# A change to a kernel

A Trainium2 kernel in raw Bass. Each change is traced through the code before it is run; then its result is given, and at the end why.

## The inputs

From the reference program:

~~~python
D_MODEL = 1024
BATCH = 1
SEQ = 256
DEPTH = 2
N_A_LAYERS = DEPTH // 2
N_B_LAYERS = DEPTH - N_A_LAYERS
MLSTM_HEADS = 4
MLSTM_INNER = 2 * D_MODEL
MLSTM_HEAD_DIM = MLSTM_INNER // MLSTM_HEADS
CONV_WIDTH = 4
MLSTM_CHUNK = 128
ATTN_HEADS = 16
ATTN_HEAD_DIM = D_MODEL // ATTN_HEADS
MOBA_BLOCK = 256
MOBA_TOPK = 3
MOBA_QCHUNK = 32
N_EXPERTS = 16
N_GROUPS = 4
EXPERTS_PER_GROUP = N_EXPERTS // N_GROUPS
MOE_TOPK = 2
D_FF_EXPERT = 512
MOE_ROW_BLOCK = 256
DEEPNORM_ALPHA = (2.0 * DEPTH) ** 0.25
DEEPNORM_BETA = (8.0 * DEPTH) ** -0.25
LN_EPS = 1e-5
N_MOD_PER_LAYER = 6
D_FF = 2816
FFN_RESID = 0.5
EPS = 1e-6
GM_WIDTH = 512
GM_GROUPS = 4
GM_GROUP_DIM = GM_WIDTH // GM_GROUPS
GM_CHUNK = 128
MLA_HEADS = 8
MLA_Q_RANK = 384
MLA_KV_RANK = 256
MLA_NOPE = 64
MLA_ROPE = 32
MLA_QK_DIM = MLA_NOPE + MLA_ROPE
MLA_V = 64
MLA_WIDTH = MLA_HEADS * MLA_V
ROPE_THETA = 10000.0
Q_BLOCK = 128
SSD_HEADS = 8
SSD_HEAD_DIM = 64
SSD_INNER = SSD_HEADS * SSD_HEAD_DIM
SSD_GROUPS = 2
def setup_inputs(seed=0):
    out = dict(first_inputs(seed))
    for name, value in second_inputs(seed + 1).items():
        if name != "x":
            out[name + "_2"] = value
    return out
def setup_inputs(seed=0):
    import zlib
    import numpy as np
    out = dict(_drawn_inputs(seed))
    spreads = {}
    factors = {'a_gn_g': 8.0,
     'a_skip': 8.0,
     'gm_v_norm_2': 7.39,
     'mla_q_norm_2': 8.0,
     'mla_kv_norm_2': 5.56,
     'mla_q_gain_2': 8.0,
     'mla_k_gain_2': 8.0,
     'ssd_conv_b_2': 3.019}
    for name, (base, spread) in spreads.items():
        noise = np.random.default_rng([zlib.crc32(name.encode()), seed]).standard_normal(out[name].shape)
        drawn = base * np.exp(spread * noise) if base else spread * noise
        out[name] = __import__('jax').numpy.asarray(drawn.astype(out[name].dtype))
    for name, factor in factors.items():
        out[name] = (out[name] * factor).astype(out[name].dtype)
    return out
~~~

## The kernel

This version passes the check below. Parts that the changes do not touch are left out, as marked.

~~~python
from contextlib import ExitStack
import numpy as np
import concourse.bass as bass
from concourse import mybir
F32 = mybir.dt.float32
F32R = mybir.dt.float32r
I32 = mybir.dt.int32
ALU = mybir.AluOpType
ACT = mybir.ActivationFunctionType
AX = mybir.AxisListType
P = 128
T = 256
TT = T // P
D = 1024
DC = D // P
DEPTH = 2
ALPHA = float(np.float32((2.0 * DEPTH) ** 0.25))
# ... lines 18 to 22 left out
DIC = DI // P
DH = DI // NH
DHC = DH // P
CONV = 4
PAD = CONV - 1
AH = 16
AD = D // AH
NE = 16
# ... lines 31 to 51 left out
O_XBC = O_Z + SI
O_DT = O_XBC + XBC
O_G = O_DT + SH
# ... lines 55 to 61 stand in the diff
HB = 128
SLOTS = 64
PAIRS = NE // 2
PAIR_UNITS = 6
PAIR_LOOP = (1, PAIRS // 2 - 1)
PAIR_STEPS = ("g", "u", "xg0", "xg1", "hT", "S", "d0", "d1")
LAST_STEPS = ("g", "u", "hT", "S", "d0", "d1")
BODY = 4
# ... lines 70 to 76 stand in the diff
    [("conv_w2", 64), ("conv_b2", 16)],
]
SOURCES = {"b_ada": "b_ada", "c": "c", "kvn": "mla_kv_norm_2", "ln_g": "ln_g", "ln_b": "ln_b", "conv_w": "a_conv_w",
# ... lines 80 to 82 left out
class Signal:
    def __init__(self, sem):
        self.sem, self.seen = sem, {}
    def upto(self, who, n=1):
        self.seen[who] = self.seen.get(who, 0) + n
        return self.seen[who]
def build(nc, A, out):
    ctx = ExitStack()
    with ctx:
        def sb(name, shape, dt=F32):
            return ctx.enter_context(nc.sbuf_tensor(name, shape, dt))
        def sem(name):
            return ctx.enter_context(nc.semaphore(name))
        wring = sb("wring", [P, WSLOTS, WCOLS])
        X = sb("X", [P, DC, T])
        H = sb("H", [P, DC, T])
        with nc.sbuf_tensor("H2", [P, DC, T], F32) as H2:
# ... lines 100 to 103 left out
        pcol = sb("pcol", [P, 4, P])
        ident = sb("ident", [P, P])
        ones = sb("ones", [P, P])
        upper = sb("upper", [P, TT, T])
        neg_st = sb("neg_st", [P, TT, T])
        neg_qk = sb("neg_qk", [P, TT, T])
        alibi = sb("alibi", [P, TT, T])
# ... lines 111 to 116 stand in the diff
        wr = sb("wr", [P, DC, NE])
        wif = sb("wif", [P, DIC, 2 * NH])
        bif = sb("bif", [NH, 2])
        brb = sb("brb", [P, NE])
        dtb = sb("dtb", [P, DEPTH, SH])
        alb = sb("alb", [P, DEPTH, SH])
        dsk = sb("dsk", [P, DEPTH, SI // P])
# ... lines 124 to 132 left out
        nrm = sb("nrm", [P, 2, T])
        sm = sb("sm", [P, 540])
        with nc.sbuf_tensor("arena", [P, 18904], F32) as arena:
# ... lines 136 to 151 left out
        bank = [ctx.enter_context(nc.psum_tensor(f"bank{i}", [P, 512], F32)) for i in range(4)]
# ... lines 153 to 163 left out
        col = {}
        for t, rows in enumerate(TABLE):
# ... lines 166 to 169 left out
        def vec(name, i):
            t, r = col[name]
            return pcol[:, t, r + i:r + i + 1]
        def mod(layer, s, which, k):
            i = ((layer * 2 + s) * 3 + which) * DC + k
            return mods[:, i:i + 1]
        def kvmod(which, k):
            i = DEPTH * 6 * DC + which * DC + k
            return mods[:, i:i + 1]
        w_landed = [sem(f"w_landed{i}") for i in range(WSLOTS)]
# ... lines 180 to 186 stand in the diff
        pool_steps = sem("pool_steps")
        act_steps = sem("act_steps")
# ... lines 189 to 191 left out
        h_ready = Signal(sem("h_ready"))
        h2_ready = Signal(sem("h2_ready"))
        x_ready = Signal(sem("x_ready"))
        sum_ready = Signal(sem("sum_ready"))
# ... lines 196 to 199 left out
        pad_cleared = Signal(sem("pad_cleared"))
# ... lines 201 to 215 left out
        h_hi_ready = Signal(sem("h_hi_ready"))
        h_lo_ready = Signal(sem("h_lo_ready"))
# ... lines 218 to 223 stand in the diff
        slots_ready = sem("slots_ready")
        gated_ready = sem("gated_ready")
        over_summed = sem("over_summed")
        flagged = sem("flagged")
        scattered = sem("scattered")
        over_landed, over_filled, over_moved, over_up, over_silu, over_scaled, over_hid, over_down = (
            [sem(f"over_{what}{l}") for l in range(DEPTH)]
            for what in ("landed", "filled", "moved", "up", "silu", "scaled", "hid", "down"))
        down_done = Signal(sem("down_done"))
# ... lines 233 to 259 left out
        def bank_of(name):
            return bank[uses[name] % 4]
        def full(name):
            k = uses[name]
            return bank_full[k % 4], k // 4 + 1
        def drained(name):
            k = uses[name]
            return bank_drained[k % 4], k // 4 + 1
# ... lines 268 to 292 left out
        def raw_tile(phase, q):
            _, tag, k, cols, m = split[phase][1][q]
# ... lines 295 to 298 left out
        first = 0
# ... lines 300 to 308 left out
        xin = view(512, TT, D)
        xm = view(0, DIC, PAD + T)
# ... lines 311 to 373 left out
        def _(pe):
            mm = nc.tensor.matmul
            def fill(name):
                k = len(uses)
                uses[name] = k
                if k >= 4:
                    pe.wait_ge(bank_drained[k % 4], k // 4)
                return bank[k % 4]
            def filled(name, ins):
                ins.then_inc(bank_full[uses[name] % 4], 1)
# ... lines 384 to 400 left out
            def part_product(phase, q, hi, lo, fresh=False):
                first, tiles = split[phase]
                name, _, n, _, _ = tiles[q]
                b = fill(name)
                for i, (w, x) in enumerate(((wt_hi, hi), (wt_lo, hi), (wt_hi, lo))):
                    if i < 2:
                        pe.wait_ge((wt_hi_ready, wt_lo_ready)[i], first + q + 1)
                    w = part_tile(w, phase, q)
                    for k in range(n):
                        if fresh and i != 1:
                            ready = x_lo_ready if i else x_hi_ready
                            pe.wait_ge(ready.sem, ready.upto("pe"))
                        last = mm(b[:, 0:T], w[:, k, :].bitcast(F32R), x[:, k, :].bitcast(F32R),
                                  start=(i + k == 0), stop=(i == 2 and k == n - 1))
                filled(name, last)
            def split_by(phase, q):
                freed[-1] = wt_lo_ready, split[phase][0] + q + 1
            def column_sums(name, src, n, fresh=None, moved=None):
                b = fill(name)
                for k in range(n):
                    if fresh is not None:
                        pe.wait_ge(fresh.sem, fresh.upto("pe"))
                    if moved is not None:
                        pe.wait_ge(*drained(f"{moved}{k}"))
# ... lines 425 to 443 stand in the diff
                for k in range(DC):
                    g = 32 * (k % 4)
                    last = mm(b[g:g + 32, :], cT[:, k, :], w[:, k, :], start=(k < 4), stop=(k >= DC - 4),
                              skip_group_check=True)
                filled(f"ada{n}", last)
                used_by(f"ada{n}")
            def ada_turn(n):
                pe.wait_ge(*drained(f"ada{n}"))
                b = fill(f"adaT{n}")
# ... lines 453 to 463 stand in the diff
                for m in range(4):
                    product(f"w_in{4 * n + m}", w[:, :, m * P:(m + 1) * P], H, h_ready if n + m == 0 else None)
                used_by(f"w_in{4 * n + 3}")
                for a in ADA_IN[n]:
                    ada_unit(a)
                    if a > ADA_FIRST:
                        ada_turn(a - 1)
            ada_turn(ADA_UNITS - 1)
# ... lines 472 to 554 left out
            def layer_norm(tag, y=None):
                column_sums(f"{tag}.mean", X, DC, None if y else sum_ready, y)
                column_sums(f"{tag}.var", SQ, DC, squared)
            def rms_norm(tag):
                column_sums(f"{tag}.ms", SQ, DC, squared)
            def swiglu(tag):
# ... lines 561 to 577 left out
                    last.then_inc(bank_full[k % 4], 1)
                def down(i, j, first=False, final=False):
                    for ready in (w_hi_ready, w_lo_ready):
# ... lines 581 to 586 stand in the diff
                                      skip_group_check=True)
                    last.then_inc(down_done.sem, 1)
                up(0, 0, True)
                turns, rest = divmod(STEPS - 1, BODY)
                for j in range(BODY):
                    up(0, j + 1)
                    down(0, j, first=(j == 0))
# ... lines 594 to 606 left out
            def routing(l):
                b = fill(f"logits{l}")
                for i in range(TT):
                    for k in range(DC):
                        if i == 0:
                            pe.wait_ge(h_ready.sem, h_ready.upto("pe"))
# ... lines 613 to 636 left out
            def moe(l):
                for n in range(2 * TT):
                    pe.wait_ge(*drained(f"ht{l}.{n}"))
                pe.wait_ge(slots_ready, PAIRS * l + 1)
# ... lines 641 to 656 left out
                def done(i, odd, step, ins):
# ... lines 658 to 664 left out
                def pair(i, odd):
                    first, last_pair = (isinstance(i, int) and 2 * i + odd == p for p in (0, PAIRS - 1))
                    for n in range(2):
                        pe.wait_ge(*(drained(names[n]) if first else pair_drained(l, i, odd - 1, f"xg{n}")))
# ... lines 669 to 671 left out
                    if not last_pair:
                        pe.wait_ge(slots_ready, i * 2 + (PAIRS * l + odd + 2))
# ... lines 674 to 679 left out
                    done(i, odd, "hT", last)
                    pe.wait_ge(gated_ready, i * 2 + (PAIRS * l + odd + 1))
                    b = take(i, odd, "S")
                    for j in range(TT):
                        last = nc.tensor.transpose(b[:, j * P:(j + 1) * P],
                                                   slot_g[:, j, :, :].rearrange("p e s -> p (e s)"), ident[:, :])
                    done(i, odd, "S", last)
                    w = [unit(i, odd, 4 + e, FE // P, D) for e in range(2)]
                    pe.wait_ge(*pair_drained(l, i, odd, "hT"))
                    for n in range(2):
                        done(i, odd, f"d{n}", halves(take(i, odd, f"d{n}"), hidT, FE // P, w, slice(n * 512, (n + 1) * 512)))
# ... lines 691 to 696 stand in the diff
                all_pairs(pe, pair)
                for p in range(PAIRS):
                    i, odd = divmod(p, 2)
                    for step in LAST_STEPS if p == PAIRS - 1 else PAIR_STEPS:
# ... lines 701 to 954 left out
            pe.wait_ge(x_ready.sem, DC * (1 + 2 * DEPTH))
# ... lines 956 to 964 left out
        def _(act):
            f = nc.scalar.activation
            def evac(name, dst, src=None, func=ACT.Copy, last=True, **kw):
                act.wait_ge(*full(name))
                ins = f(dst, bank_of(name)[0:dst.shape[0], 0:T] if src is None else src, func, **kw)
                if last:
                    ins.then_inc(drain_sem(name), 1)
            for t, rows in enumerate(TABLE):
# ... lines 973 to 981 stand in the diff
                act.dma_start(wr[:, :, :], A["moe_w_router"].rearrange("(k p) n -> p k n", p=P)).then_inc(small_landed, 16)
                act.dma_start(brb[:, :], A["moe_b_router"].partition_broadcast(P)).then_inc(small_landed, 16)
                act.dma_start(posi[:, :], A["positions_2"].rearrange("o (i p) -> p (o i)", p=P)).then_inc(small_landed, 16)
                act.dma_start(dtb[:, :, :], A["ssd_dt_bias_2"].partition_broadcast(P)).then_inc(small_landed, 16)
                act.dma_start(alb[:, :, :], A["ssd_a_log_2"].partition_broadcast(P)).then_inc(small_landed, 16)
                act.dma_start(gmw[:, :, :, :], A["gm_w_s_2"].rearrange("l g t s -> t l g s")).then_inc(small_landed, 16)
                act.dma_start(bsb[:, :, :, :], A["gm_b_s_2"].partition_broadcast(P)).then_inc(small_landed, 16)
                act.dma_start(gainb[:, 0, :, :], A["mla_q_gain_2"].partition_broadcast(P)).then_inc(small_landed, 16)
                act.dma_start(gainb[:, 1, :, :], A["mla_k_gain_2"].partition_broadcast(P)).then_inc(small_landed, 16)
                for l in range(DEPTH):
# ... lines 992 to 997 left out
            f(cT[:, :, :], pcol[:, t, r:r + DC].unsqueeze(2).broadcast_to([P, DC, 32]), ACT.Silu).then_inc(c_ready, 1)
# ... lines 999 to 1003 left out
            def conv_silu(m, dst, bias, n):
                act.wait_ge(conv_summed.sem, conv_summed.upto("act"))
                f(dst[:, m, :], dst[:, m, :], ACT.Silu, bias=vec(bias, n)).then_inc(conv_ready.sem, 1)
            act.wait_ge(pad_cleared.sem, pad_cleared.upto("act"))
# ... lines 1008 to 1021 left out
            def softplus_tail(e, u):
                act.wait_ge(abs_ready.sem, abs_ready.upto("act"))
                f(e, e, ACT.Exp, scale=-1.0).then_inc(aexp_ready.sem, 1)
# ... lines 1025 to 1027 left out
            for h in range(NH):
# ... lines 1029 to 1034 left out
                if h == 0:
                    act.wait_ge(rows_made.sem, rows_made.upto("act"))
                    f(lrow[6], lrow[6], ACT.Exp, scale=-1.0).then_inc(emt_ready.sem, 1)
# ... lines 1038 to 1048 left out
                f(W[:, 1, P:T], W[:, 1, P:T], ACT.Exp, bias=ucol[:, NH + h:NH + h + 1]).then_inc(wexp_ready.sem, 1)
# ... lines 1050 to 1052 left out
            def high(phase, q):
                first, tiles = split[phase]
# ... lines 1055 to 1058 left out
                if q >= WBUFS:
                    act.wait_ge(*full(tiles[q - WBUFS][0]))
                f(part_tile(wt_hi, phase, q).bitcast(F32R), raw_tile(phase, q), ACT.Copy).then_inc(wt_hi_ready, 1)
            def squares(fresh, moved=None):
                for k in range(DC):
                    if moved is None:
                        act.wait_ge(fresh.sem, fresh.upto("act"))
# ... lines 1066 to 1074 stand in the diff
            def routing(l):
                act.wait_ge(*drained(f"logits{l}"))
                f(sm[:, 32:64], sm[:, 32:64], ACT.Exp).then_inc(router_exp.sem, 1)
                for n in range(2 * TT):
                    i, half = divmod(n, 2)
                    evac(f"ht{l}.{n}", Htok[:, i, half * 512:(half + 1) * 512], bank_of(f"ht{l}.{n}")[:, :])
            def moe(l):
                for n in range(2):
                    evac(f"xg{l}.{n}", XG[:, 4 * n:4 * n + 4, :].rearrange("p k s -> p (k s)"), bank_of(f"xg{l}.{n}")[:, :])
                def move(i, odd, step, dst, func=ACT.Copy):
                    act.wait_ge(*pair_full(l, i, odd, step))
                    f(dst, pair_bank(l, i, odd, step)[:, :], func).then_inc(pair_drain_sem(l, i, odd, step), 1)
# ... lines 1087 to 1107 left out
            def swiglu(tag, n):
# ... lines 1109 to 1114 left out
                def step(i, j, ahead=2):
# ... lines 1116 to 1121 left out
                    if ahead >= 1:
                        if not (isinstance(i, int) and i == j == 0):
                            act.wait_ge(down_done.sem, i * BODY + (d0 + j))
                        high(i, j + 1, 2)
                high(0, 0, 0)
                for k in range(DC):
                    act.wait_ge(h_ffn_ready.sem, h_ffn_ready.upto("act"))
                    f(h_hi[:, k, :].bitcast(F32R), H[:, k, :], ACT.Copy).then_inc(h_hi_ready.sem, 1)
# ... lines 1130 to 1142 left out
            def attention(tag, heads, o):
                def exps(h):
                    act.wait_ge(score_ready.sem, score_ready.upto("act"))
                    S, E, c = Ss[h % 2], Es[h % 3], 64 + 8 * (h % 2)
                    f(E[:, 0, 0:P], S[:, 0, 0:P], ACT.Exp, bias=sm[:, c:c + 1], accum_out=sm[:, c + 2:c + 3])
                    f(E[:, 1, :], S[:, 1, :], ACT.Exp, bias=sm[:, c + 1:c + 2], accum_out=sm[:, c + 3:c + 4]) \
                        .then_inc(prob_exp.sem, 1)
                def turned(h):
                    name = f"{tag}.p{h}"
                    evac(name, PTs[h % 2][:, 0, :], last=False)
                    evac(name, PTs[h % 2][:, 1, P:T], bank_of(name)[:, T + P:2 * T])
                for it in range(heads + 3):
                    if it < heads:
                        exps(it)
                    if 2 <= it < heads + 2:
# ... lines 1158 to 1171 stand in the diff
                for i in range(TT):
                    evac(f"bv{n}.{i}", va[:, i, n * 512:(n + 1) * 512], bank_of(f"bv{n}.{i}")[:, :])
# ... lines 1174 to 1183 stand in the diff
                rms_norm(f"mx{l}")
                t = f"m{l}."
                for m in range(3):
# ... lines 1187 to 1191 left out
                for i in range(TT):
                    evac(f"{t}kr{i}", krs[:, i, :], bank_of(f"{t}kr{i}")[:, 0:ROPE])
                act.wait_ge(pad_cleared.sem, pad_cleared.upto("act"))
# ... lines 1195 to 1205 left out
                for n, src in enumerate((Qt, Kt)):
# ... lines 1207 to 1223 left out
                    f(qkb[n], qkb[n], ACT.Sqrt, scale=1.0 / QK, bias=eps_rms[:, :]).then_inc(qkstd_ready.sem, 1)
# ... lines 1225 to 1236 left out
                f(sm[:, 80:82], sm[:, 80:82], ACT.Sqrt, scale=1.0 / GMW, bias=eps_rms[:, :]).then_inc(vsq_ready.sem, 1)
# ... lines 1238 to 1247 left out
                for h in range(SH):
                    act.wait_ge(*full(f"{t}ss{h}"))
# ... lines 1250 to 1252 left out
                    f(x_hi[:, h, :].bitcast(F32R), H[:, h, :], ACT.Copy).then_inc(x_hi_ready.sem, 1)
# ... lines 1254 to 1262 left out
                for n in range(NB):
                    for m in range(DC):
# ... lines 1265 to 1267 left out
                        if m == 0:
# ... lines 1269 to 1275 left out
                            if n:
                                act.wait_ge(*full(f"{t}br{n - 1}.{DC - 1}"))
# ... lines 1278 to 1293 left out
        def _(dve):
            v = nc.vector
            tt, ts, stt = v.tensor_tensor, v.tensor_scalar, v.scalar_tensor_tensor
            steps = [0]
            def link(ins):
                ins.then_inc(dve_steps, 1)
                steps[0] += 1
                dve.wait_ge(dve_steps, steps[0])
            def moved(name, ins):
                ins.then_inc(drain_sem(name), 1)
            def rows(ap, n):
# ... lines 1305 to 1324 stand in the diff
                moved(f"adaT{n}", v.tensor_reduce(mods[:, 4 * n:4 * n + 4], src, AX.X, ALU.add))
            def finish_ada(n0, n1):
                for n in range(n0, n1):
                    dve.wait_ge(*drained(f"adaT{n}"))
# ... lines 1329 to 1344 stand in the diff
                link(ts(X[:, :, :], X[:, :, :], ALPHA, None, ALU.mult))
            modulate(H, 0, 0, h_ready)
            scale_residual()
            def conv(src, dst, m, taps):
                link(ts(dst[:, m, :], src[:, m, 0:T], taps[0], None, ALU.mult))
                for j in range(1, CONV):
                    ins = stt(dst[:, m, :], src[:, m, j:j + T], taps[j], dst[:, m, :], ALU.mult, ALU.add)
# ... lines 1352 to 1364 left out
            def log1p_exp(e, u, d, z):
# ... lines 1366 to 1368 left out
                ts(z, d, 0.0, None, ALU.is_equal).then_inc(plus_one.sem, 1)
# ... lines 1370 to 1379 left out
            stt(lrow[7], lrow[1], -1.0, lrow[1], ALU.mult, ALU.max).then_inc(abs_ready.sem, 1)
# ... lines 1381 to 1389 left out
            def mlstm_num(h):
                dve.wait_ge(*full(f"den{h}"))
# ... lines 1392 to 1397 left out
                for a in range(2):
                    name = f"num{h}.{a}"
                    dve.wait_ge(*full(name))
                    moved(name, tt(hm[:, 2 * a:2 * a + 2, :], bank_of(name)[:, :].rearrange("p (a t) -> p a t", a=2),
                                   rows(den_s, 2), ALU.mult))
                dve.wait_ge(*full(f"gmean{h}"))
                moved(f"gmean{h}", ts(nrm[:, 1, :], bank_of(f"gmean{h}")[:, 0:T], -1.0 / DH, None, ALU.mult))
                dve.wait_ge(*drained(f"gmean{h}"))
                tt(hm, hm, rows(nrm[:, 1, :], DHC), ALU.add).then_inc(hc_ready.sem, 1)
# ... lines 1407 to 1418 left out
            for h in range(NH):
                if h > 0:
                    mlstm_num(h - 1)
                for i in range(TT):
                    dve.wait_ge(*full(f"v{h}.{i}"))
# ... lines 1424 to 1426 left out
                dve.wait_ge(*full(f"mbc{h}"))
                b, W = bank_of(f"mbc{h}"), Wm[h % 2]
                tt(W[:, 0, :], b[:, 0:T], neg_st[:, 0, :], ALU.add)
                tt(W[:, 1, P:T], b[:, P:T], neg_st[:, 1, P:T], ALU.add).then_inc(dlog_ready.sem, 1)
                moved(f"mbc{h}", v.tensor_copy(den_s, b[:, T:2 * T]))
                dve.wait_ge(*full(f"mS{h}"))
                dve.wait_ge(wexp_ready.sem, wexp_ready.upto("dve"))
                b = bank_of(f"mS{h}")
                stt(Pm[h % 2][:, 0, :], b[:, 0:T], DH ** -0.5, W[:, 0, :], ALU.mult, ALU.mult)
# ... lines 1436 to 1448 stand in the diff
                moved(f"{tag}.mean", ts(nrm[:, 1, :], bank_of(f"{tag}.mean")[:, 0:T], -1.0 / D, None, ALU.mult))
                dve.wait_ge(*drained(f"{tag}.mean"))
                for m in range(DC):
# ... lines 1452 to 1468 stand in the diff
                for k in range(DC):
                    stt(H[:, k, :], X[:, k, :], vec(gain, l * DC + k), nrm[:, 0, :], ALU.mult, ALU.mult) \
                        .then_inc(ready.sem, 1)
                dve.wait_ge(ready.sem, ready.upto("dve", DC))
            def low(phase, q):
                first, tiles = split[phase]
                if q < len(tiles):
                    dve.wait_ge(wt_hi_ready, first + q + 1)
# ... lines 1477 to 1481 left out
            def routing(l):
# ... lines 1483 to 1486 left out
                dve.wait_ge(*full(f"logits{l}"))
# ... lines 1488 to 1521 left out
                dve.wait_ge(*full(f"rank{l}"))
# ... lines 1523 to 1531 left out
            def weigh_slots(l, i, odd):
                dve.wait_ge(slots_ready, i * 2 + (PAIRS * l + odd + 1))
                tt(slot_g, slot, by_slots(gate_t, i, odd), ALU.mult).then_inc(gated_ready, 1)
            def moe(l):
# ... lines 1536 to 1540 left out
                v.tensor_reduce(sm[:, 264:265], sm[:, 232:264], AX.X, ALU.add).then_inc(over_summed, 1)
                dve.wait_ge(*full(f"over{l}"))
                moved(f"over{l}", v.tensor_copy(sm[0:1, 265:266], bank_of(f"over{l}")[0:1, 0:1]))
                dve.wait_ge(*drained(f"over{l}"))
                ts(over_flag[0:1, l:l + 1], sm[0:1, 265:266], 0.5, None, ALU.is_gt).then_inc(flagged, 1)
                def pair(i, odd):
                    last_pair = isinstance(i, int) and 2 * i + odd == PAIRS - 1
                    if not last_pair:
                        first = isinstance(i, int) and 2 * i + odd == 0
                        dve.wait_ge(*(full(f"xg{l}.1") if first else pair_full(l, i, odd - 1, "xg1")))
                        dve.wait_ge(gated_ready, i * 2 + (PAIRS * l + odd + 1))
# ... lines 1552 to 1556 left out
                    v.tensor_copy(S_e, pair_bank(l, i, odd, "S")[:, 0:T]).then_inc(pair_drain_sem(l, i, odd, "S"), 1)
                    if not last_pair:
                        weigh_slots(l, i, odd + 1)
                    dve.wait_ge(*pair_full(l, i, odd, "d0"))
# ... lines 1561 to 1567 stand in the diff
                    blocks = FE // HB
                    dve.wait_ge(over_moved[l], NE // 2 + 1)
                    with dve.Fori(0, NE) as e:
# ... lines 1571 to 1577 left out
            def swiglu(tag, n):
# ... lines 1579 to 1601 left out
                for k in range(DC):
                    dve.wait_ge(h_hi_ready.sem, h_hi_ready.upto("dve"))
                    tt(h_lo[:, k, :].bitcast(F32R), H[:, k, :], h_hi[:, k, :], ALU.subtract).then_inc(h_lo_ready.sem, 1)
# ... lines 1605 to 1616 left out
            def attention(tag, heads, score):
# ... lines 1618 to 1620 left out
                def scores(h):
                    name, c, S = f"{tag}.s{h}", 64 + 8 * (h % 2), Ss[h % 2]
                    dve.wait_ge(*full(name))
# ... lines 1624 to 1628 left out
                    ts(sm[:, c:c + 2], sm[:, c + 4:c + 6], -1.0, None, ALU.mult).then_inc(score_ready.sem, 1)
                def normed(h):
# ... lines 1631 to 1634 left out
                    ts(E[:, 1, :], E[:, 1, :], sm[:, c + 7:c + 8], None, ALU.mult).then_inc(prob_ready.sem, 1)
# ... lines 1636 to 1640 left out
            def rotary_angles():
                two_pi = 2 * np.pi
                c1 = 6.28125
# ... lines 1644 to 1649 left out
                for i in range(TT):
                    last = ts(ang[:, i * HR:(i + 1) * HR], invf[:, :], posf[:, i:i + 1], None, ALU.mult)
                link(last)
                link(ts(cs, ang, 1.0 / two_pi, magic, ALU.mult, ALU.add))
                link(ts(cs, cs, magic, None, ALU.subtract))
                for c in (c1, c2, c3):
                    link(stt(ang, cs, -c, ang, ALU.mult, ALU.add))
                lim = 3.1415925
                link(ts(sn, ang, lim, -lim, ALU.min, ALU.max))
                link(ts(cs, ang, np.pi / 2, None, ALU.add))
# ... lines 1660 to 1681 stand in the diff
            done = [0]
# ... lines 1683 to 1690 stand in the diff
                half_step(f"f1{l}")
                rms_norm(f"mx{l}", "mix", l, h_ready)
                t = f"m{l}."
                v.memset(xb[:, :, 0:PAD], 0.0).then_inc(pad_cleared.sem, 1)
                dve.wait_ge(pad_cleared.sem, pad_cleared.upto("dve"))
                x8, a8, u8 = sm[:, 128:144], sm[:, 144:160], sm[:, 160:176]
                dtv, da = sm[:, 416:432].rearrange("p (i h) -> p i h", i=TT), sm[:, 432:448].rearrange("p (i h) -> p i h", i=TT)
                for name, src, n, gain, r in (("cq", cq, 3, "qn", 0), ("ckv", ckv, 2, "kvn", 1)):
                    dve.wait_ge(*drained(f"{t}{name}ms"))
                    link(v.reciprocal(nrm[:, r, :], nrm[:, r, :]))
# ... lines 1701 to 1707 left out
                dve.wait_ge(*full(f"{t}dt"))
# ... lines 1709 to 1712 left out
                stt(a8, x8, -1.0, x8, ALU.mult, ALU.max).then_inc(abs_ready.sem, 1)
# ... lines 1714 to 1718 left out
                for n, src in enumerate((Qt, Kt)):
                    ss = sm[:, 96 + 16 * n:112 + 16 * n]
                    if n:
                        dve.wait_ge(*full(f"{t}wT"))
# ... lines 1723 to 1725 left out
                    v.tensor_reduce(ss, qksq.rearrange("p (h d) -> p h d", d=QK), AX.X, ALU.add).then_inc(qkstd_ready.sem, 1)
# ... lines 1727 to 1751 left out
                for g in range(GMG):
                    dve.wait_ge(*full(f"{t}sp{g}"))
# ... lines 1754 to 1760 left out
                for i in range(TT):
                    dve.wait_ge(*full(f"{t}xs{i}"))
# ... lines 1763 to 1765 left out
                for g in range(SG):
                    dve.wait_ge(*full(f"{t}cb{g}"))
# ... lines 1768 to 1776 left out
                def output(c):
                    name = f"{t}y{2 * c}"
                    dve.wait_ge(*full(name))
# ... lines 1780 to 1804 left out
                for n in range(NB):
# ... lines 1806 to 1812 left out
                    for m in range(DC):
                        name, gate = f"{t}br{n}.{m}", sig[n % 2][:, m, :]
                        dve.wait_ge(*full(name))
# ... lines 1816 to 1829 left out
                for m in range(DC):
                    dve.wait_ge(*full(f"{t}o{m}"))
# ... lines 1832 to 1837 left out
        def _(sp):
# ... lines 1839 to 1963 left out
        def _(pool):
            g = nc.gpsimd
            n_steps = [0]
            def link(ins):
                ins.then_inc(pool_steps, 1)
                n_steps[0] += 1
                pool.wait_ge(pool_steps, n_steps[0])
# ... lines 1971 to 2017 left out
~~~

## The check

Each version is built for the chip and then run in the instruction-level simulator with its race detector on. The run must end, and the outputs must be finite and agree with the reference within bounds. A version can fail by a data race, a semaphore race, a deadlock, NaN or inf, wrong values, a read of memory that it has not written, or a refusal by the build. The simulator fills memory that was never written with NaN and refuses most reads of bytes that still belong to an earlier tile.

## Change 1, to the kernel above

~~~diff
--- before.py
+++ after.py
@@ -55,7 +55,7 @@
 NB = 3
 WSLOTS = 4
 WCOLS = DC * (512 + SH)
-ADA_FIRST = 6
+ADA_FIRST = 4
 ADA_UNITS = (DEPTH * 6 + 2) * D // 512
 ADA_IN = [[n for n in range(ADA_FIRST, ADA_UNITS) if (n - ADA_FIRST) * 8 // (ADA_UNITS - ADA_FIRST) == i]
           for i in range(8)]
@@ -70,7 +70,7 @@
 STEPS = FF // HB
 WBUFS = 3
 TABLE = [
-    [("b_ada", 112), ("c", 8), ("kvn", 4)],
+    [("c", 8), ("b_ada", 112), ("kvn", 4)],
     [("ln_g", 32), ("ln_b", 32), ("conv_w", 64)],
     [("conv_b", 16), ("gn_g", 16), ("skip", 16), ("ffn1", 16), ("mix", 16), ("ffn2", 16), ("gmv", 8), ("ssdn", 8),
      ("qn", 6)],
@@ -111,6 +111,7 @@
         slot_no = sb("slot_no", [P, SLOTS])
         over_flag = sb("over_flag", [1, DEPTH], I32)
         mods = sb("mods", [P, 112])
+        lnv = sb("lnv", [P, 6, DC])
         gmw = sb("gmw", [P, DEPTH, GMG, P])
         bsb = sb("bsb", [P, DEPTH, GMG, P])
         gainb = sb("gainb", [P, 2, DEPTH, QK])
@@ -180,7 +181,7 @@
         bank_full = [sem(f"bank_full{i}") for i in range(4)]
         bank_drained = [sem(f"bank_drained{i}") for i in range(4)]
         consts_made = sem("consts_made")
-        rows_landed = sem("rows_landed")
+        rows_landed = [sem(f"rows_landed{t}") for t in range(len(TABLE))]
         small_landed = sem("small_landed")
         x_landed = sem("x_landed")
         out_landed = sem("out_landed")
@@ -218,6 +219,9 @@
         w_hi_ready, w_lo_ready = ([sem(f"{name}_{part}_ready") for name in ("gate", "up", "down")]
                                   for part in ("hi", "lo"))
         hid_ready = sem("hid_ready")
+        sum_done = sem("sum_done")
+        part_scattered = sem("part_scattered")
+        normed = Signal(sem("normed"))
         wt_hi_ready, wt_lo_ready = sem("wt_hi_ready"), sem("wt_lo_ready")
         x_hi_ready, x_lo_ready = Signal(sem("x_hi_ready")), Signal(sem("x_lo_ready"))
         y_hi_ready, y_lo_ready = Signal(sem("y_hi_ready")), Signal(sem("y_lo_ready"))
@@ -425,19 +429,20 @@
                     last = mm(b[:, 0:T], ones[:, :], src[:, k, :], start=(k == 0), stop=(k == n - 1))
                 filled(name, last)
             pe.wait_ge(consts_made, N_CONST)
-            pe.wait_ge(rows_landed, 16 * sum(len(r) for r in TABLE))
-            for t, rows in enumerate(TABLE):
-                n = sum(m for _, m in rows)
+            def table(t):
+                pe.wait_ge(rows_landed[t], 16 * len(TABLE[t]))
+                n = sum(m for _, m in TABLE[t])
                 b = fill(f"table{t}")
                 filled(f"table{t}", nc.tensor.transpose(b[:, 0:n], prow[0:n, t, :], ident[0:n, 0:n]))
-            pe.wait_ge(x_landed, 16)
-            for kk in range(DC // 2):
-                b = fill(f"x{kk}")
-                for k in range(2 * kk, 2 * kk + 2):
-                    for i in range(TT):
-                        o = (k % 2) * T + i * P
-                        last = nc.tensor.transpose(b[:, o:o + P], xin[:, i, k * P:(k + 1) * P], ident[:, :])
-                filled(f"x{kk}", last)
+            def turn_x():
+                pe.wait_ge(x_landed, 16)
+                for kk in range(DC // 2):
+                    b = fill(f"x{kk}")
+                    for k in range(2 * kk, 2 * kk + 2):
+                        for i in range(TT):
+                            o = (k % 2) * T + i * P
+                            last = nc.tensor.transpose(b[:, o:o + P], xin[:, i, k * P:(k + 1) * P], ident[:, :])
+                    filled(f"x{kk}", last)
             def ada_unit(n):
                 w = weights(f"ada{n}")[:, 0:DC * 512].rearrange("p (k n) -> p k n", k=DC)
                 b = fill(f"ada{n}")
@@ -453,11 +458,16 @@
                 for m in range(4):
                     last = nc.tensor.transpose(b[:, m * P:(m + 1) * P], adar[n % 2][:, m * P:(m + 1) * P], ident[:, :])
                 filled(f"adaT{n}", last)
+            table(0)
             pe.wait_ge(c_ready, 1)
             for n in range(ADA_FIRST):
                 ada_unit(n)
                 if n > 0:
                     ada_turn(n - 1)
+                if n == 1:
+                    turn_x()
+                    for t in range(1, len(TABLE)):
+                        table(t)
             ada_turn(ADA_FIRST - 1)
             for n in range(2 * DI // 512):
                 w = weights(f"a_w_in{n}")[:, 0:DC * 512].rearrange("p (k n) -> p k n", k=DC)
@@ -581,6 +591,8 @@
                         pe.wait_ge(ready[2], i * BODY + (d0 + j + 1))
                     pe.wait_ge(hid_ready, i * BODY + (d0 + j + 1))
                     for m in range(DC):
+                        if final and m and m % 2 == 0:
+                            last.then_inc(sum_done, 1)
                         for n, (w, x) in enumerate(((w_hi, hid_hi), (w_lo, hid_hi), (w_hi, hid_lo))):
                             last = mm(ysum(m), r(w[:, j % 2, 2, m * P:(m + 1) * P]), r(x[:, j % 2, :]),
                                       start=first and m % 2 == 0 and n == 0, stop=final and m % 2 == 1 and n == 2,
@@ -691,6 +703,8 @@
                     for step in ("S", "d0", "d1"):
                         pe.wait_ge(*pair_drained(l, i, odd, step))
                     for m in range(DC):
+                        if last_pair and m and m % 2 == 0:
+                            last.then_inc(part_scattered, 1)
                         last = mm(ysum(m), ye[:, m * P:(m + 1) * P], S_e, start=first and m % 2 == 0,
                                   stop=last_pair and m % 2 == 1, skip_group_check=True)
                     last.then_inc(scattered, 1)
@@ -973,9 +987,10 @@
                 r = 0
                 for name, n in rows:
                     act.dma_start(prow[r:r + n, t, :], A[SOURCES[name]].flatten().rearrange("(r p) -> r p", p=P)) \
-                        .then_inc(rows_landed, 16)
+                        .then_inc(rows_landed[t], 16)
                     r += n
-            act.dma_start(xin, A["x"][0].rearrange("(i p) d -> p i d", p=P)).then_inc(x_landed, 16)
+                if t == 0:
+                    act.dma_start(xin, A["x"][0].rearrange("(i p) d -> p i d", p=P)).then_inc(x_landed, 16)
             with nc.allow_non_contiguous_dma(reason="small tables"):
                 act.dma_start(wif[:, :, :], A["a_w_if"][0].rearrange("(k p) n -> p k n", p=P)).then_inc(small_landed, 16)
                 act.dma_start(bif[:, :], A["a_b_if"].rearrange("o (g h) -> h (o g)", h=NH)).then_inc(small_landed, 16)
@@ -1066,9 +1081,14 @@
                     else:
                         act.wait_ge(*drained(f"{moved}{k}"))
                     f(SQ[:, k, :], X[:, k, :], ACT.Square).then_inc(squared.sem, 1)
-            def layer_norm(tag):
+            def layer_norm(tag, outs):
                 squares(centered)
                 evac(f"{tag}.var", nrm[:, 0, :], func=ACT.Sqrt, scale=1.0 / D, bias=eps_ln[:, :])
+                for n, (dst, ready) in enumerate(outs):
+                    for k in range(DC):
+                        act.wait_ge(normed.sem, normed.upto("act"))
+                        offset = lnv[:, 2 * n + 1, k:k + 1] if dst is not X else vec("ln_b", (2 * DEPTH - 1) * DC + k)
+                        f(dst[:, k, :], dst[:, k, :], ACT.Identity, bias=offset).then_inc(ready.sem, 1)
             def rms_norm(tag, moved=None):
                 squares(x_ready, moved)
                 evac(f"{tag}.ms", nrm[:, 0, :], func=ACT.Sqrt, scale=1.0 / D, bias=eps_rms[:, :])
@@ -1158,14 +1178,14 @@
                         turned(it - 2)
                     if it >= 4 and it % 2 == 0:
                         evac(f"{tag}.o{it - 4}", o[:, (it - 4) // 2, :])
-            layer_norm("ln00")
+            layer_norm("ln00", [(H, h_ready)])
             routing(0)
             moe(0)
             act.wait_ge(rope_in.sem, rope_in.upto("act"))
             for a in range(2):
                 last = f(trig[:, a, :, :], trig[:, a, :, :], ACT.Sin)
             last.then_inc(rope_ready.sem, 1)
-            layer_norm("ln01")
+            layer_norm("ln01", [(H2, h2_ready), (H, h_ready)])
             for m in range(DC):
                 evac(f"bk{m}", ka[:, m, :])
             for n in range(2):
@@ -1174,10 +1194,10 @@
             for m in range(DC):
                 evac(f"bq{m}", qa[:, m, :], scale=AD ** -0.5)
             attention("moba", AH, oa)
-            layer_norm("ln10")
+            layer_norm("ln10", [(H, h_ready)])
             routing(1)
             moe(1)
-            layer_norm("ln11")
+            layer_norm("ln11", [(X, x_ready)])
             for l in range(DEPTH):
                 rms_norm(f"f1{l}")
                 swiglu(f"f1{l}", 2 * l)
@@ -1305,20 +1325,11 @@
                 return ap.unsqueeze(1).broadcast_to([ap.shape[0], n, ap.shape[1]])
             def each(ap, n):
                 return ap.unsqueeze(2).broadcast_to([ap.shape[0], ap.shape[1], n])
-            for t, entries in enumerate(TABLE):
-                n = sum(m for _, m in entries)
+            def table(t):
+                n = sum(m for _, m in TABLE[t])
                 dve.wait_ge(*full(f"table{t}"))
                 moved(f"table{t}", v.tensor_copy(pcol[:, t, 0:n], bank_of(f"table{t}")[:, 0:n]))
-            for kk in range(DC // 2):
-                dve.wait_ge(*full(f"x{kk}"))
-                moved(f"x{kk}", v.tensor_copy(X[:, 2 * kk:2 * kk + 2, :],
-                                              bank_of(f"x{kk}")[:, :].rearrange("p (a t) -> p a t", a=2)))
-            for t in range(len(TABLE)):
-                dve.wait_ge(*drained(f"table{t}"))
-            for kk in range(DC // 2):
-                dve.wait_ge(*drained(f"x{kk}"))
-            v.memset(xm[:, :, 0:PAD], 0.0).then_inc(pad_cleared.sem, 1)
-            dve.wait_ge(pad_cleared.sem, pad_cleared.upto("dve"))
+            table(0)
             def ada(n):
                 dve.wait_ge(*full(f"adaT{n}"))
                 src = bank_of(f"adaT{n}")[:, :].rearrange("p (m g c) -> p m g c", m=4, g=4)[:, :, :, 0]
@@ -1329,16 +1340,30 @@
                 t, r = col["b_ada"]
                 c0, c1 = 4 * n0, 4 * n1
                 link(tt(mods[:, c0:c1], mods[:, c0:c1], pcol[:, t, r + c0:r + c1], ALU.add))
-                for g in range(c0, c1, 3 * DC):
-                    first, end = (g + DC, g + 3 * DC) if g < DEPTH * 6 * DC else (g + DC, g + 2 * DC)
-                    last = ts(mods[:, first:end], mods[:, first:end], 1.0, None, ALU.add)
+                for g in range(0, 4 * ADA_UNITS, 3 * DC):
+                    first, end = max(g + DC, c0), min(g + 3 * DC, c1)
+                    if first < end:
+                        last = ts(mods[:, first:end], mods[:, first:end], 1.0, None, ALU.add)
                 link(last)
             def modulate(dst, layer, s, ready):
                 for k in range(DC):
                     ts(dst[:, k, :], X[:, k, :], mod(layer, s, 1, k), mod(layer, s, 0, k), ALU.mult, ALU.add) \
                         .then_inc(ready.sem, 1)
             for n in range(ADA_FIRST):
+                if n == 1:
+                    for kk in range(DC // 2):
+                        dve.wait_ge(*full(f"x{kk}"))
+                        moved(f"x{kk}", v.tensor_copy(X[:, 2 * kk:2 * kk + 2, :],
+                                                      bank_of(f"x{kk}")[:, :].rearrange("p (a t) -> p a t", a=2)))
+                    for t in range(1, len(TABLE)):
+                        table(t)
                 ada(n)
+            for t in range(len(TABLE)):
+                dve.wait_ge(*drained(f"table{t}"))
+            for kk in range(DC // 2):
+                dve.wait_ge(*drained(f"x{kk}"))
+            v.memset(xm[:, :, 0:PAD], 0.0).then_inc(pad_cleared.sem, 1)
+            dve.wait_ge(pad_cleared.sem, pad_cleared.upto("dve"))
             finish_ada(0, ADA_FIRST)
             def scale_residual():
                 dve.wait_ge(h_ready.sem, h_ready.upto("dve", DC))
@@ -1436,13 +1461,28 @@
                 moved(f"mS{h}", stt(Pm[h % 2][:, 1, P:T], b[:, T + P:2 * T], DH ** -0.5, W[:, 1, P:T], ALU.mult, ALU.mult))
             mlstm_num(NH - 1)
             mlstm_out(NH - 1)
-            def layer_norm(tag, layer, s, y=None):
+            def layer_norm(tag, layer, s, y=None, outs=()):
+                t, r = col["ln_g"]
+                g = pcol[:, t, r + (layer * 2 + s) * DC:r + (layer * 2 + s + 1) * DC]
+                t, r = col["ln_b"]
+                b = pcol[:, t, r + (layer * 2 + s) * DC:r + (layer * 2 + s + 1) * DC]
+                for n, (_, shift, scale, _) in enumerate(outs):
+                    tt(lnv[:, 2 * n, :], g, mods[:, scale:scale + DC], ALU.mult)
+                    tt(lnv[:, 2 * n + 1, :], b, mods[:, scale:scale + DC], ALU.mult)
+                ts(lnv[:, 4, :], g, ALPHA, None, ALU.mult)
+                link(ts(lnv[:, 5, :], b, ALPHA, None, ALU.mult))
+                for n, (_, shift, scale, _) in enumerate(outs):
+                    link(tt(lnv[:, 2 * n + 1, :], lnv[:, 2 * n + 1, :], mods[:, shift:shift + DC], ALU.add))
                 for m in range(DC):
                     if y:
                         dve.wait_ge(*full(f"{y}{m}"))
                         moved(f"{y}{m}", stt(X[:, m, :], bank_of(f"{y}{m}")[:, 0:T], mod(layer, s, 2, m), X[:, m, :],
                                              ALU.mult, ALU.add))
                     else:
+                        if m < DC - 2:
+                            dve.wait_ge(part_scattered, layer * (DC // 2 - 1) + m // 2 + 1)
+                        else:
+                            dve.wait_ge(scattered, PAIRS * (layer + 1))
                         stt(X[:, m, :], ysum(m), mod(layer, s, 2, m), X[:, m, :], ALU.mult, ALU.add) \
                             .then_inc(sum_ready.sem, 1)
                 dve.wait_ge(*full(f"{tag}.mean"))
@@ -1452,17 +1492,25 @@
                     tt(X[:, m, :], X[:, m, :], nrm[:, 1, :], ALU.add).then_inc(centered.sem, 1)
                 dve.wait_ge(*drained(f"{tag}.var"))
                 link(v.reciprocal(nrm[:, 0, :], nrm[:, 0, :]))
+                if not outs:
+                    for m in range(DC):
+                        stt(X[:, m, :], X[:, m, :], g[:, m:m + 1], nrm[:, 0, :], ALU.mult, ALU.mult).then_inc(normed.sem, 1)
+                    normed.upto("dve", DC)
+                    return
+                for n, (dst, _, _, ready) in enumerate(outs):
+                    for m in range(DC):
+                        stt(dst[:, m, :], X[:, m, :], lnv[:, 2 * n, m:m + 1], nrm[:, 0, :], ALU.mult, ALU.mult) \
+                            .then_inc(normed.sem, 1)
+                    ready.upto("dve", DC)
+                dve.wait_ge(normed.sem, normed.upto("dve", DC * len(outs)))
                 for m in range(DC):
-                    last = tt(X[:, m, :], X[:, m, :], nrm[:, 0, :], ALU.mult)
+                    last = stt(X[:, m, :], X[:, m, :], lnv[:, 4, m:m + 1], nrm[:, 0, :], ALU.mult, ALU.mult)
                 link(last)
-                final = layer == DEPTH // 2 and s == 1
                 for m in range(DC):
-                    i = (layer * 2 + s) * DC + m
-                    last = ts(X[:, m, :], X[:, m, :], vec("ln_g", i), vec("ln_b", i), ALU.mult, ALU.add)
-                    if final:
-                        last.then_inc(x_ready.sem, 1)
-                if not final:
-                    link(last)
+                    last = ts(X[:, m, :], X[:, m, :], lnv[:, 5, m:m + 1], None, ALU.add)
+                link(last)
+            def modulation(layer, s):
+                return (layer * 2 + s) * 3 * DC, ((layer * 2 + s) * 3 + 1) * DC
             def rms_norm(tag, gain, l, ready):
                 dve.wait_ge(*drained(f"{tag}.ms"))
                 link(v.reciprocal(nrm[:, 0, :], nrm[:, 0, :]))
@@ -1561,7 +1609,6 @@
                     v.tensor_copy(ye[:, 0:512], pair_bank(l, i, odd, "d0")[:, :]) \
                         .then_inc(pair_drain_sem(l, i, odd, "d0"), 1)
                 all_pairs(dve, pair)
-                dve.wait_ge(scattered, PAIRS * (l + 1))
                 dve.wait_ge(flagged, l + 1)
                 flag = dve.value_load(over_flag[0:1, l:l + 1], min_val=0, max_val=1)
                 with dve.If(flag > 0):
@@ -1660,22 +1707,15 @@
                 link(ts(ang, cs, np.pi, None, ALU.is_gt))
                 link(stt(cs, ang, -two_pi, cs, ALU.mult, ALU.add))
                 ts(cs, cs, lim, -lim, ALU.min, ALU.max).then_inc(rope_in.sem, 1)
-            layer_norm("ln00", 0, 0, "y0.")
-            modulate(H, 0, 1, h_ready)
-            scale_residual()
+            layer_norm("ln00", 0, 0, "y0.", [(H, *modulation(0, 1), h_ready)])
             routing(0)
             rotary_angles()
             moe(0)
-            layer_norm("ln01", 0, 1)
-            for k in range(DC):
-                ts(H2[:, k, :], X[:, k, :], kvmod(1, k), kvmod(0, k), ALU.mult, ALU.add).then_inc(h2_ready.sem, 1)
-            modulate(H, 1, 0, h_ready)
-            scale_residual()
+            kv_shift = DEPTH * 6 * DC
+            layer_norm("ln01", 0, 1, None, [(H2, kv_shift, kv_shift + DC, h2_ready), (H, *modulation(1, 0), h_ready)])
             attention("moba", AH, lambda h, dst, b, i, n: stt(dst, alibi[:, i, 0:n], 2.0 ** (-8.0 * (h + 1) / AH), b,
                                                               ALU.mult, ALU.add))
-            layer_norm("ln10", 1, 0, "y1.")
-            modulate(H, 1, 1, h_ready)
-            scale_residual()
+            layer_norm("ln10", 1, 0, "y1.", [(H, *modulation(1, 1), h_ready)])
             routing(1)
             moe(1)
             layer_norm("ln11", 1, 1)
@@ -1683,8 +1723,11 @@
             def half_step(tag):
                 swiglu(tag, done[0] // STEPS)
                 done[0] += STEPS
-                dve.wait_ge(down_done.sem, done[0])
                 for m in range(DC):
+                    if m < DC - 2:
+                        dve.wait_ge(sum_done, (done[0] // STEPS - 1) * (DC // 2 - 1) + m // 2 + 1)
+                    else:
+                        dve.wait_ge(down_done.sem, done[0])
                     stt(X[:, m, :], ysum(m), 0.5, X[:, m, :], ALU.mult, ALU.add).then_inc(x_ready.sem, 1)
             for l in range(DEPTH):
                 rms_norm(f"f1{l}", "ffn1", l, h_ffn_ready)
~~~

### Trace

1. The hunks in order.
 - `ADA_FIRST` 6 to 4; `ADA_IN` is recomputed.
 - `TABLE[0]` puts `c` before `b_ada`.
 - New SBUF `lnv` [P, 6, 8], F32, 192 bytes per partition.
 - `rows_landed` becomes one semaphore per table; new `sum_done`, `part_scattered`, `normed`.
 - PE: `table(t)` and `turn_x()` become functions, called between ada units.
 - PE: early increments in the final `down` and in the last `pair`.
 - ACT: row DMAs use `rows_landed[t]`; `xin` is loaded after table 0.
 - ACT: `layer_norm` adds the offset by `ACT.Identity`, incrementing `h_ready`, `h2_ready` or `x_ready`.
 - DVE: prologue reordered, `finish_ada` bounds, `layer_norm` rewritten, `scattered` wait moved, `half_step` waits split, three `modulate`/`scale_residual` groups and the H2 loop removed.

2. Bank order in the prologue. PE fills table0 k0, ada0 k1, ada1 k2, adaT0 k3, x0..x3 k4..k7, table1..3 k8..k10, ada2 k11, adaT1 k12, ada3 k13, adaT2 k14, adaT3 k15. DVE drains table0, adaT0, x0..x3, table1..3, adaT1, adaT2, adaT3; ACT drains the ada units. Does any `fill` wait on something later? x0 (bank 0) needs table0; x1 and x2 need ada0 and ada1 from ACT; x3 needs adaT0. table1 needs x0. ada2 (bank 3, count 2) needs x3. adaT1 (bank 0, count 3) needs table1. ada3 needs table2, adaT2 needs table3, adaT3 (bank 3, count 3) needs ada2. Every need precedes it on PE and in the consumer's order, so there is no cycle here.

3. `c_ready` now comes before tables 1 to 3 exist. `cT` reads `pcol[:, t, r:r + DC]`, and `c` sits in table 0, drained before. The wait in front of it is in left-out lines; with `c` in table 0 it needs only table0. The ACT evacuations of ada0..3 are also left out. The printed `act.wait_ge(pad_cleared.sem, ...)` follows those left-out lines after `cT`, and DVE now clears the pad only after `ada(3)`. ACT evacuating ada before that wait gives no cycle; no printed line shows otherwise.

4. Arena overlap: `xin` is columns 512..2559 and `xm` 0..4143. Could the memset of `xm` hit live `xin` or the row staging? The waits on `drained` of all tables and all x moved together with the memset and stand before it. A drained x implies its PE transposes finished. `rows_landed[0]` is waited at 48, its three DMAs times 16, so only the full sum passes it.

5. `finish_ada(0, 4)`: c0=0, c1=16. g=0 gives 8..16; g=24 gives 32..16, skipped. `last` is bound. `modulate(H, 0, 0, ...)` uses columns 0..15, all finished. For the remainder c0=16, c1=112: 16..24, 32..48, 56..72, 80..96, 104..112. Each scale and gate column gets its 1.0 once. The gate at 16..23 now belongs to the second part. Is it finished before ln00? The call is unseen, but columns 24..39 were already needed by the modulate directly after ln00, and old lines 1660 to 1665 show nothing between, nor does the old `layer_norm`; the second part therefore ends before ln00. `ADA_IN` is now three units per step, a size that also occurred with 22 units.

6. `lnv` values. For ln00, `modulation(0, 1)` is (24, 32), as `mod(0,1,0,·)` and `mod(0,1,1,·)`. Row 0 is g·scale, row 1 is b·scale, then plus shift after a `link`. H = xhat·row0 on DVE, plus row1 on ACT, which equals (xhat·g+b)·scale+shift. X becomes xhat·row4 + row5, with ALPHA in both, replacing `scale_residual`. KV gives (96, 104), matching `kvmod`. ln11 uses g and `vec("ln_b", 24 + k)`, without ALPHA, as before. The arithmetic agrees.

7. Reuse of `lnv`: can ln01 overwrite row 1 while ACT reads it? ACT's Identity increments `h_ready`; PE routing waits all eight for `logits0`; DVE `routing(0)` waits `full("logits0")`. That closes it. Before ln10, attention's consumption of H does the same. Rows 4 and 5 are DVE-only, with `link` between.

8. `normed` counts. ln00 reaches 8, ln01 24, ln10 32, ln11 40. ACT waits 1..40 singly, with outs outer and k inner as DVE issues. DVE waits 8, 24, 32 before overwriting X, so its reads of X have ended. The nested `def normed(h)` is local to `attention`, so the Signal is not shadowed in `layer_norm`.

9. `h_ready` now has two incrementers. DVE gives the first eight, ACT three groups of eight, and DVE again in `rms_norm`. Could DVE's later group mix with ACT's? ln10's group is consumed by PE for `logits1`, which DVE waits on. `ready.upto("dve", DC)` keeps DVE's count aligned. For `x_ready`, ACT gives 8 in ln11, then its own `squares` wait on them; DVE reaches X through `drained` of the rms sum, and `half_step` comes later. The total 8·(1+4)=40 still meets PE's last wait.

10. `nrm[:, 0, :]` after ln11: ACT writes it again at the f1 rms. ACT has waited all eight `normed`, each raised by the instruction that read `nrm`, so no read is outstanding. H and H2 are written after `drained(var)`, as the old modulates were.

11. `part_scattered`: in the last pair the increment goes on the matmuls of m=1, 3, 5, three per layer. DVE waits layer·3+1 for m=0,1; +2 for 2,3; +3 for 4,5; `scattered` 8·(layer+1) for 6,7. Is there a bank conflict while PE goes on? `start` on even m and `stop` on odd m pair the sums in one bank, and DVE reads a pair only after its odd matmul. The Trainium skill's PSUM page says different banks do not collide and matmuls complete in program order.

12. `sum_done`: `final` increments on the last n of m=1, 3, 5. With `done[0]` = STEPS the base is 0, then 3, 6, 9. m=6,7 wait `down_done`. The counts match four calls.

13. The moved `scattered` wait: between its old and new place stand the flag load and the overflow branch, whose body is partly left out. On the ordinary path only `lnv` is written before the new waits. The overflow body cannot be judged from the printed lines.

14. Legality and space: `stt` with a [P, 1] pointer and two SBUF tensors is already the `rms_norm` form; everything starts at partition 0. Identity with a per-partition bias is an ordinary ACTIVATE, and the Trainium skill's ScalarE page allows pointer bias. Growth is 192 bytes; the total cannot be formed. Six more semaphores are small against the 256 on the core, of which some are reserved.

15. No fault is found. The riskiest new access is DVE reading `ysum` pairs while PE still accumulates into others; `dve.wait_ge(part_scattered, layer * (DC // 2 - 1) + m // 2 + 1)` closes it. The residual doubt is in the left-out ACT prologue and the overflow branch. The forecast is a pass.

Verdict before the run: it passes the check (chance of passing: 82 in 100).

### Result

The version passed the check.

## Why change 1 passed

A near version failed with a data race:

~~~text
PsumBankConflict: PSUM bank conflict (core 0): DVE READ(yacc0) and the earlier PE WRITE(yacc0) both use PSUM bank 4, partitions 0-31, and nothing orders them: the earlier instruction is PE instruction #1716 and engine DVE is only synchronized with PE instructions through #1715.
Prior Instruction I-2148 :  PE Matmult out=[dt.float32@yacc0_set+256:[[512, 128], [1, 256]]] in=[dt.float32@arena_set+6144:[[18904, 128], [1, 256]], dt.float32@arena_set+5248:[[18904, 128], [1, 128]]] start_tensor_calc=False stop_tensor_calc=True tile_size=(128, 128) tile_position=(0, 0)  update:S[part_scattered]++1
[cut]
~~~

From that version to this one:

~~~diff
--- before.py
+++ after.py
@@ -592,5 +592,5 @@
                     pe.wait_ge(hid_ready, i * BODY + (d0 + j + 1))
                     for m in range(DC):
-                        if final and m:
+                        if final and m and m % 2 == 0:
                             last.then_inc(sum_done, 1)
                         for n, (w, x) in enumerate(((w_hi, hid_hi), (w_lo, hid_hi), (w_hi, hid_lo))):
@@ -704,5 +704,5 @@
                         pe.wait_ge(*pair_drained(l, i, odd, step))
                     for m in range(DC):
-                        if last_pair and m:
+                        if last_pair and m and m % 2 == 0:
                             last.then_inc(part_scattered, 1)
                         last = mm(ysum(m), ye[:, m * P:(m + 1) * P], S_e, start=first and m % 2 == 0,
@@ -1480,6 +1480,6 @@
                                              ALU.mult, ALU.add))
                     else:
-                        if m < DC - 1:
-                            dve.wait_ge(part_scattered, layer * (DC - 1) + m + 1)
+                        if m < DC - 2:
+                            dve.wait_ge(part_scattered, layer * (DC // 2 - 1) + m // 2 + 1)
                         else:
                             dve.wait_ge(scattered, PAIRS * (layer + 1))
@@ -1725,6 +1725,6 @@
                 done[0] += STEPS
                 for m in range(DC):
-                    if m < DC - 1:
-                        dve.wait_ge(sum_done, (done[0] // STEPS - 1) * (DC - 1) + m + 1)
+                    if m < DC - 2:
+                        dve.wait_ge(sum_done, (done[0] // STEPS - 1) * (DC // 2 - 1) + m // 2 + 1)
                     else:
                         dve.wait_ge(down_done.sem, done[0])
~~~

The place most easily broken is the early read of the sums. `ysum(m)` is 256 fp32 columns, so `ysum(0)` and `ysum(1)` share one 2 KiB bank. The rule is from the Trainium skill's PSUM page: two engines may not use one bank in the same quadrant at once, even at different columns. A semaphore must therefore guard the bank, not the half.

The near version incremented under `if last_pair and m:`, so the first increment sat on the m=0 matmul. DVE waited for `layer * (DC - 1) + m + 1`, which for layer 0 and m=0 is 1, and read `ysum(0)` while PE could still write `ysum(1)`. The message shows this: the PE write is at `yacc0_set+256`, with `stop_tensor_calc=True` and `S[part_scattered]++1`, and DVE is synchronized only one PE instruction short of it, through #1715.

Here `if last_pair and m and m % 2 == 0:` puts the increments on the m=1, 3 and 5 matmuls, and DVE waits for `layer * (DC // 2 - 1) + m // 2 + 1`. Chunks 6 and 7 wait for `scattered`. PE's later writes go to other banks.

`sum_done` in `half_step` had the same flaw in the near version by its code; the message printed is about `part_scattered` alone. The simulator pass settles nothing about the chip.

The trace in hindsight. The forecast was right. Step 11 decided it: it asked about the bank conflict and closed it with the paired increments and waits; step 15 named that access as the riskiest. Recounted: `part_scattered` rises three per layer, `sum_done` bases are 0, 3, 6 and 9, `normed` goes 8, 24, 32, 40, and the bank uses k0 to k15 hold.

Step 3 rested on the left-out ACT evacuations, step 5 inferred the place of an unseen `finish_ada` call, and step 13 left the overflow body open. The pass settles steps 3 and 5 for this run; whether the overflow branch was taken is not printed, so that doubt remains.

To carry over. When a change lets DVE read PSUM sums before PE finishes the whole set, count how many sums share a bank, and check that each wait covers PE's last write to that bank, not only to the columns read.
